# A change to a kernel

A Trainium2 kernel in Tile for eight cores. Each change is traced through the code before it is run; then its result is given, and at the end why.

## The inputs

From the reference program:

~~~python
D_MODEL = 1024
BATCH = 1
SEQ = 256
DEPTH = 2
GRID_W = 64
HEAD_DIM = 64
A_HEADS = 8
A_KV_HEADS = 2
A_GROUPS = A_HEADS // A_KV_HEADS
Q_BLOCK = 128
ROPE_THETA = 10000.0
POOL_WINDOWS = (2, 4, 8, 16)
POOL_GROUP = 128
POOL_WIDTH = POOL_GROUP * len(POOL_WINDOWS)
C_HEADS = 8
NA_ROWS = 8
NA_COLS = 16
A_Q = A_HEADS * HEAD_DIM
A_KV = A_KV_HEADS * HEAD_DIM
C_W = C_HEADS * HEAD_DIM
N_BRANCH = 3
BRANCH_WIDTH = 512
IN_WIDTHS = (A_Q, A_KV, A_KV, POOL_WIDTH, C_W, C_W, C_W, N_BRANCH * D_MODEL)
D_IN = sum(IN_WIDTHS)
D_FF = 2816
CONV_W = 3
EPS = 1e-6
kernel_name = "hybrid_gated_axial_pool_natten_encoder"
_drawn_inputs = setup_float32
def setup_float32(seed: int = 0) -> dict:
    key = jax.random.key(0)
    ks = jax.random.split(key, 20)
    n = lambda k, shape, s: jax.random.normal(k, shape, jnp.float32) * s
    L, D = DEPTH, D_MODEL
    return {
        "x": n(ks[0], (BATCH, SEQ, D), 1.0),
        "norm_mix_pre": 1.0 + n(ks[1], (L, D), 0.1),
        "norm_mix_post": 1.0 + n(ks[2], (L, D), 0.1),
        "norm_ffn_pre": 1.0 + n(ks[3], (L, D), 0.1),
        "norm_ffn_post": 1.0 + n(ks[4], (L, D), 0.1),
        "w_in": n(ks[5], (L, D, D_IN), D ** -0.5),
        "b_gate": n(ks[6], (L, N_BRANCH * D), 0.1),
        "qk_norm_q": 1.0 + n(ks[7], (L, HEAD_DIM), 0.1),
        "qk_norm_k": 1.0 + n(ks[8], (L, HEAD_DIM), 0.1),
        "w_pool": n(ks[9], (L, len(POOL_WINDOWS), POOL_GROUP, POOL_GROUP), POOL_GROUP ** -0.5),
        "pool_scale": 1.0 + n(ks[10], (L, POOL_WIDTH), 0.1),
        "rpb": n(ks[11], (L, C_HEADS, 2 * NA_ROWS - 1, 2 * NA_COLS - 1), 0.5),
        "w_branch": n(ks[12], (L, N_BRANCH, BRANCH_WIDTH, D), BRANCH_WIDTH ** -0.5),
        "w_out": n(ks[13], (L, D, D), D ** -0.5),
        "w_up": n(ks[14], (L, D, 2 * D_FF), D ** -0.5),
        "conv_w": n(ks[15], (L, CONV_W, 2 * D_FF), CONV_W ** -0.5),
        "conv_b": n(ks[16], (L, 2 * D_FF), 0.01),
        "w_down": n(ks[17], (L, D_FF, D), D_FF ** -0.5),
    }
def setup_float32(seed=0):
    import zlib
    import numpy as np
    out = dict(_drawn_inputs(seed))
    spreads = {}
    factors = {'qk_norm_q': 4.442, 'qk_norm_k': 4.386, 'conv_b': 4.959}
    for name, (base, spread) in spreads.items():
        noise = np.random.default_rng([zlib.crc32(name.encode()), seed]).standard_normal(out[name].shape)
        drawn = base * np.exp(spread * noise) if base else spread * noise
        out[name] = __import__('jax').numpy.asarray(drawn.astype(out[name].dtype))
    for name, factor in factors.items():
        out[name] = (out[name] * factor).astype(out[name].dtype)
    return out
def setup_inputs():
    return {k: jnp.asarray(v).astype(jnp.bfloat16) for k, v in setup_float32(0).items()}
~~~

## The kernel

This version passes the check below. Parts that the changes do not touch are left out, as marked.

~~~python
import numpy as np
import ml_dtypes
from concourse import mybir
import concourse.bass as bass
A = mybir.ActivationFunctionType
O = mybir.AluOpType
AX = mybir.AxisListType
BF = mybir.dt.bfloat16
F32 = mybir.dt.float32
ALL = ("core_a", "core_b", "hbm")
GROUPS = [list(range(8))]
EPS = 1e-6
# ... lines 13 to 24 left out
def _const_tables():
    cols = []
    pos = 0
    def add(name, arr):
# ... lines 29 to 35 left out
    add("ident", np.eye(128))
# ... lines 37 to 39 left out
    add("flip", flip)
    swp = np.zeros((128, 128))
    swp[p ^ 16, p] = 1
    add("swp", swp)
# ... lines 44 to 48 left out
    add("selp", sel)
    selr = np.zeros((128, 128))
    selr[rows % 16 < 4] = 1.0 / 1024
    add("selr", selr)
# ... lines 53 to 55 left out
    add("selc", selc)
# ... lines 57 to 60 left out
    add("m01", ok.astype(np.float32))
    add("mneg", np.where(ok, 0.0, NEG))
# ... lines 63 to 90 left out
def kernel(tc, ins, outs):
    nc = tc.nc
    out = outs[0]
    V, S, G, T = nc.vector, nc.scalar, nc.gpsimd, nc.tensor
# ... lines 95 to 101 left out
    with ExitStack() as es:
        sb = es.enter_context(tc.sbuf_pool(name="sb", bufs=1))
        tmp = es.enter_context(tc.sbuf_pool(name="tmp", bufs=1))
        pp = es.enter_context(tc.psum_pool(name="pp", bufs=1))
        def ps(dt=F32):
            return pp.tile([128, 512 if dt == F32 else 1024], dt, name="bank", tag="bank", bufs=5)
        ET = mybir.EngineType
        es.enter_context(
            tc.manual_schedule(engines={ET.Activation, ET.DVE, ET.PE, ET.Pool, ET.SP})
        )
        def sync_after(a, b):
            tc.add_manual_dep(
                a.ins,
                b.ins.name,
                mybir.DependencyInfo(mybir.DependencyClass.Sync, mybir.DependencyReason.DATA),
                reason="pace",
            )
        big = []
        gate = [None]
        def ld(out, in_, depth=3):
            d = nc.sync.dma_start(out=out, in_=in_)
            if len(big) >= depth:
                sync_after(d, big[-depth])
            if gate[0] is not None:
                sync_after(d, gate[0])
# ... lines 127 to 132 stand in the diff
        ys_r = [sb.tile([128, 8, 256], BF, name="ys_r")] * L
        yp_r = [sb.tile([128, 8, 128], BF, name="yp_r")] * L
        mg_r = [sb.tile([128, 8, 256], BF, name="mg_r")] * L
        ac_r = [[sb.tile([128 if j < 2 else 96, 8, 256], BF, name=f"ac_r{j}") for j in range(3)]] * L
        fg_r = sb.tile([128, 8, 256], BF, name="fg_r")
        mx_r = sb.tile([128, 8, 256], BF, name="mx_r")
        fx_r = sb.tile([128, 8, 256], BF, name="fx_r")
        fs_r = sb.tile([128, 256], BF, name="fs_r")
        fo_r = [sb.tile([128, 8, 65], F32, name=f"fo_r{t}") for t in range(2)]
        cb = sb.tile([128, cb_np.shape[1]], BF, name="cb")
        nc.sync.dma_start(out=cb[:, 0:128], in_=cbd[:, 0:128])
        xn = sb.tile([128, 2, 1024], BF, name="xn", tag="xn")
        for t in range(2):
            nc.sync.dma_start(out=xn[:, t], in_=ins["x"][0, t * 128 : t * 128 + 128])
        xno = sb.tile([128, 2, 128], BF, name="xno")
        def C(name, p0=0, p1=128):
            o, n = CB[name]
            return cb[p0:p1, o : o + n]
        ident = C("ident")
        loadq = []
        def ldq(out, in_):
            loadq.append(lambda: ld(out, in_))
# ... lines 155 to 161 left out
        def load_win(l, a, b):
# ... lines 163 to 175 left out
            for dst, src, n in segs[a:b]:
                nk = 1 if n == 64 else 2
                for q in range(nk):
                    k0, k1 = q * 8 // nk, (q + 1) * 8 // nk
                    ldq(
                        win[l][:, k0:k1, dst : dst + n],
                        w[128 * k0 : 128 * k1, bass.ds(src, n)].rearrange("(k p) c -> p k c", p=128),
# ... lines 183 to 198 left out
                for q in range(2):
                    ldq(
                        wup[l][h][:, 4 * q : 4 * q + 4],
                        wu[512 * q : 512 * q + 512, bass.ds(pid * 352 + 2816 * h, 352)].rearrange(
                            "(k p) c -> p k c", p=128
                        ),
                    )
        def load_wdn(l):
            wdp.append(sb.tile([128, 8, 256], BF, name=f"wdp{l}", tag="wdp"))
            wdt.append(sb.tile([96, 8, 128], BF, name=f"wdt{l}", tag="wdt"))
            wd = ins["w_down"][l].rearrange("(r a) c -> r a c", r=8)
            for q in range(2):
                ldq(
                    wdp[l][:, 4 * q : 4 * q + 4].rearrange("p r (j c) -> p r j c", j=2),
                    wd[4 * q : 4 * q + 4, 0:256]
                    .rearrange("r (p j) c -> p r (j c)", j=2)
                    .rearrange("p r (j c) -> p r j c", j=2),
                )
            ldq(wdt[l][:], wd[:, 256:352].rearrange("r p c -> p r c"))
        vra = sb.tile([32, 128], BF, name="vra")
        vrb = sb.tile([32, 128], BF, name="vrb")
# ... lines 220 to 225 stand in the diff
        V.memset(zz[:], 0.0)
        V.memset(vra[:], 0.0)
        V.memset(vrb[:], 0.0)
        braw = [sb.tile([128, 2, 256], BF, name=f"braw{l}") for l in range(L)]
        mgt = sb.tile([128, 2, 128], BF, name="mgt")
        gfb = sb.tile([128, 128], BF, name="gfb")
        rp = ins["rpb"][:, :, :, :]
        def load_braw(l, eng):
            for t in range(2):
                for r2 in range(2):
                    src = bass.AP(
                        rp.tensor, rp.offset + l * 465 + (7 - 2 * t - r2) * 31 - 48, [[1, 64], [31, 4], [1, 64]]
                    )
                    eng.dma_start(
                        out=braw[l][64 * r2 : 64 * r2 + 64, t].rearrange("p (a j) -> p a j", a=4), in_=src
                    )
        G.dma_start(out=vra[0:16], in_=ins["norm_mix_pre"].rearrange("l (k c) -> (l k) c", k=8))
        for vi, nm in enumerate(("qk_norm_q", "qk_norm_k")):
            G.dma_start(out=vra[16:18, 64 * vi : 64 * vi + 64], in_=ins[nm][:, :])
        vrp = sb.tile([8, 128], BF, name="vrp")
        G.dma_start(out=vrb[0:16], in_=ins["norm_ffn_pre"].rearrange("l (k c) -> (l k) c", k=8))
        G.dma_start(out=vrb[16:18], in_=ins["norm_mix_post"][:, :])
        G.dma_start(out=vrb[18:20], in_=ins["norm_ffn_post"][:, :])
        G.dma_start(out=vrp[:], in_=ins["pool_scale"].rearrange("l (g c) -> (l g) c", g=4))
        def load_small():
            q = G
# ... lines 252 to 269 left out
        def pump(n, after=None):
            for i in range(n):
                f = loadq.pop(0)
                if i == 0 and after is not None:
                    gate[0] = after
                f()
        new_win(0)
        load_win(0, 0, 2)
        pump(2)
        nc.sync.dma_start(out=cb[:, 128:], in_=cbd[:, 128:])
        nc.sync.dma_start(out=rope[:], in_=roped[:])
        load_win(0, 2, 4)
        pump(2)
        load_braw(0, nc.sync)
        load_win(0, 4, 7)
        pump(4)
        load_small()
        nc.sync.dma_start(out=mgt[:], in_=mgd[bass.ds(pid, 1)].rearrange("o p a t -> (o p) a t"))
        load_win(0, 7, 10)
        load_branch(0)
        pump(len(loadq))
        load_wup(0, (1,))
        load_wo(0)
        load_wup(0, (0,))
        load_wdn(0)
        def fill(n):
            p = ps()
            for i in range(n):
                T.matmul(p[:], zz[:, 0:128], zz[:], start=True, stop=True)
        fill(5)
        NLE, GEL = "natural_log_exp_and_others", "gelu_apprx_tanh_and_others"
# ... lines 301 to 307 stand in the diff
        for h in range(2):
            V.memset(blk64[64 * h : 64 * h + 64, 64 * h : 64 * h + 64], 1.0 / 64)
        ubt = [sb.tile([128, 2, 258], BF, name=f"ub{i}") for i in range(2)]
        for i in range(2):
            V.memset(ubt[i][:], 0.0)
        xb = sb.tile([128, 8, 256], BF, name="xb")
        x32 = sb.tile([128, 8, 256], F32, name="x32")
        xg = sb.tile([128, 8, 256], BF, name="xg")
        xf = sb.tile([128, 8, 256], BF, name="xf")
        rmg = sb.tile([128, 8, 256], BF, name="rmg", tag="rmg")
        xown = sb.tile([128, 256], F32, name="xown")
        msc = sb.tile([128, 2], F32, name="msc")
        va = sb.tile([128, 32], F32, name="va")
        lvs = sb.tile([128, 88], F32, name="lvs")
        vb, vp, cc_ = lvs[:, 0:32], lvs[:, 32:40], lvs[:, 40:88]
        hb = sb.tile([128, 6], F32, name="hb")
        hpm = sb.tile([128, 2], F32, name="hpm")
        gsq = sb.tile([128, 4], F32, name="gsq")
        gfg = sb.tile([128, 1], F32, name="gfg")
        gfm = sb.tile([128, 2], F32, name="gfm")
        selw = sb.tile([128, 3, 16], BF, name="selw")
        ropet = [sb.tile([128, 512], F32, name=f"ropet{l}") for l in range(L)]
        gsw = sb.tile([128, 2], F32, name="gsw")
        def T32(nm, **k):
            return tmp.tile([128, 256], F32, name=nm, **k)
        def gpre(l, k):
            return va[:, 8 * l + k : 8 * l + k + 1]
        def gffn(l, k):
            return vb[:, 8 * l + k : 8 * l + k + 1]
        def hold(i):
            return pp.tile([128, 512], F32, name=f"hold{i}", tag=f"hold{i}", bufs=1)
        def rope_tables(l, e):
# ... lines 340 to 342 left out
            for i in range(2):
                o = 68 * i
                e.tensor_tensor(
# ... lines 346 to 348 left out
                    O.add,
                )
        biasm = [sb.tile([128, 2, 256], BF, name=f"biasm{l}") for l in range(L)]
        def make_bias(l, e):
            for t in range(2):
                v3 = lambda x: x[:, t].rearrange("p (a j) -> p a j", a=4)
                e.tensor_tensor(
                    v3(biasm[l]), v3(braw[l]), C("m01").unsqueeze(1).broadcast_to([128, 4, 64]), O.mult
                )
                e.tensor_tensor(
                    v3(biasm[l]), v3(biasm[l]), C("mneg").unsqueeze(1).broadcast_to([128, 4, 64]), O.add
# ... lines 360 to 365 left out
        def make_diag(l, e, a, b):
            if a == 0:
                dg.append(sb.tile([128, 18, 128], BF, name=f"dg{l}", tag="dg"))
            for h, j, w in DGI[a:b]:
                n = 128 if j < 2 else 96
                e.tensor_scalar(
                    dg[l][0:n, (h * 3 + j) * 3 + w, 0:n], C("ident", 0, n)[:, 0:n], ccol(l, h, j, w), None, O.mult
                )
        wfp = [sb.tile([128, 4, 128], BF, name=f"wfp{l}") for l in range(L)]
        def fuse_pool(l):
            st = {}
            def tr():
                st["pt"] = ps(BF)
                for q in range(4):
                    T.transpose(st["pt"][:, q * 128 : q * 128 + 128], wpl[l][:, q], ident)
            def scale():
                for g in range(4):
                    V.tensor_scalar(wbb[l][:, g], wbb[l][:, g], vp[:, 4 * l + g : 4 * l + g + 1], None, O.mult)
            def cp():
                st["w"] = tmp.tile([128, 4, 128], BF, name="wpt")
                S.copy(
                    st["w"][:].rearrange("d g (q s) -> d s g q", s=4),
                    st["pt"][:, 0:512].rearrange("d (s g q) -> d s g q", s=4, g=4),
                )
            def finish():
                pf = ps()
                for g in range(4):
                    T.matmul(pf[:, g * 128 : g * 128 + 128], st["w"][:, g], wbb[l][:, g], start=True, stop=True)
                S.copy(wfp[l][:].rearrange("p a b -> p (a b)"), pf[:])
            return tr, scale, cp, finish
        def rstd_col():
            c = tmp.tile([128, 2], F32, name="rcol", bufs=2)
            S.activation(c[:], msc[:], A.Ln, bias=epsc[:])
            S.activation(c[:], c[:], A.Exp, scale=-0.5)
            return c
        def diag(out, c, e):
            for t in range(2):
                if e is S:
                    S.activation(out[:, t], ident, A.Copy, scale=c[:, t : t + 1])
                else:
# ... lines 406 to 412 stand in the diff
                T.matmul(p[:, t * 128 : t * 128 + 128], ones32[:], d[:, t], start=True, stop=True)
            return p
        def ecol(e):
            ec = tmp.tile([128, 2], F32, name="ec")
            V.tensor_scalar(ec[:], msc[:], EPS, EPS * EPS, O.mult, O.add)
            return diag(tmp.tile([128, 2, 128], BF, name="ed"), ec, e)
        sscr = tmp.tile([128, 1024], BF, name="sscr", tag="ot0")
        whl = sb.tile([128, 2, 8, 128], BF, name="whl", tag="rmg")
        for t in range(2):
            S.activation(sscr[:], xn[:, t], A.Square, accum_out=msc[:, t : t + 1])
        pts = [ps(BF), ps(BF)]
        def xtr(t, ks):
            for k in ks:
                T.transpose(
                    pts[k // 4][:, (k % 4) * 256 + t * 128 : (k % 4) * 256 + t * 128 + 128],
                    xn[:, t, k * 128 : k * 128 + 128],
                    ident,
                )
        xtr(0, range(8))
        ptv = ps(BF)
        T.transpose(ptv[:, 0:32], vra[:, :], C("ident", 0, 32)[:, 0:32])
        xtr(1, range(8))
        fill(2)
        V.tensor_copy(va[:], ptv[:, 0:32])
        for h in range(4):
            V.tensor_copy(
                xb[:, 2 * h : 2 * h + 2].rearrange("p a b -> p (a b)"),
                pts[h // 2][:, 512 * (h % 2) : 512 * (h % 2) + 512],
            )
        def whi(k, e):
            if e is V:
                V.tensor_scalar(whl[:, 0, k], win[0][:, k, 0:128], gpre(0, k), None, O.mult)
            else:
                S.activation(whl[:, 0, k], win[0][:, k, 0:128], A.Copy, scale=gpre(0, k))
        for k in range(8):
            whi(k, S)
        for k in range(8):
            V.scalar_tensor_tensor(
                whl[:, 1, k], win[0][:, k, 0:128], gpre(0, k), whl[:, 0, k], O.mult, O.subtract
            )
# ... lines 453 to 458 stand in the diff
        def rope0():
            gsp = ps()
            T.matmul(gsp[:, 0:2], swp32[:], va[:, 16:18], start=True, stop=True)
            return gsp
        def late_vectors():
            vps2 = ps(BF)
            T.transpose(vps2[:, 0:32], vrb[:, :], C("ident", 0, 32)[:, 0:32])
            T.transpose(vps2[:, 32:40], vrp[:, :], C("ident", 0, 8)[:, 0:8])
            for j in range(3):
                src = cv[:, j : 256 : 2] if j < 2 else cv[:, 256:352]
                n = 128 if j < 2 else 96
                T.transpose(vps2[0:n, 40 + 16 * j : 56 + 16 * j], src, C("ident", 0, 16)[:, 0:16])
            for t in range(2):
                T.transpose(vps2[:, 128 + 128 * t : 256 + 128 * t], xno[:, t], ident)
            return vps2
        def late_vectors1(vps2):
            S.copy(lvs[:, 0:72], vps2[:, 0:72])
            S.copy(lvs[0:96, 72:88], vps2[0:96, 72:88])
            S.copy(xown[:], vps2[:, 128:384])
        def late_vectors2(e):
            e.tensor_scalar(hb[:], vb[:, 20:26], 0.5, None, O.mult)
# ... lines 480 to 484 left out
            for i, c in enumerate((0, 1, 2)):
                e.tensor_scalar(selw[:, i], cb[:, o + 16 : o + 32], gsq[:, c : c + 1], None, O.mult)
                e.tensor_tensor(selw[:, i], selw[:, i], cb[:, o : o + 16], O.add)
        selx = lambda: cb[:, CB["selp"][0] + 32 : CB["selp"][0] + 48]
        es.enter_context(nc.allow_low_precision("bf16")) if hasattr(nc, "allow_low_precision") else None
        allbufs = ys_r[:1] + yp_r[:1] + mg_r[:1] + ss_r + ac_r[0] + [mx_r, fg_r, fx_r, fs_r] + fo_r
# ... lines 491 to 494 left out
        def bcast(dst, src, pattern="R p f -> S p R f"):
            sem = sems.pop(0)
            inc = cc.remote_dma_broadcast_einops(dst, src, remote_sem=sem, repeat=pattern)
            cc.wait_inc(sem, inc, acquire=[dst])
        def send_post(p, scale_sq, gcol, g2, sel, ssdst, xdst):
            payg = tmp.tile([128, 256], BF, name="payg")
            S.activation(payg[:], p[:, 0:256], A.Copy, scale=g2)
# ... lines 502 to 505 left out
            S.activation(sq[:], p[:, 0:256], A.Square, scale=scale_sq)
# ... lines 507 to 516 left out
        def stats(ssr, e, mid=None):
            pr, prc = ps(), ps()
            for t in range(2):
                T.matmul(
                    prc[:, 3 * t : 3 + 3 * t], ssr[:, t * 128 : t * 128 + 128], C("selc"), start=True, stop=True
                )
            T.matmul(pr[:, 0:256], C("selr"), ssr[:], start=True, stop=True)
            pc = prc[:, 0:6].rearrange("p (t i) -> p t i", t=2)
            rc = tmp.tile([128, 2], F32, name="rc", bufs=2)
            S.activation(rc[:], pc[:, :, 0], A.Ln, bias=epsc[:])
            lr = T32("lr")
            S.activation(lr[:], pr[:, 0:256], A.Ln, bias=epsc[:])
            S.activation(rc[:], rc[:], A.Exp, scale=-0.5)
            a = tmp.tile([128, 2], F32, name="cha")
            V.tensor_tensor(a[:], pc[:, :, 1], rc[:], O.mult)
            V.tensor_tensor(a[:], a[:], pc[:, :, 2], O.add)
            e.tensor_tensor(a[:], a[:], rc[:], O.mult)
            e.tensor_tensor(msc[:], msc[:], a[:], O.add)
            r = T32("r")
            S.activation(r[:], lr[:], A.Exp, scale=-0.5)
            if mid is not None:
                mid()
            return r, rc, rstd_col()
        def xup(k, mix, r, old, new, e, t=None):
            if t is None:
                t = T32("xt0" if e is V else "xt1", bufs=2)
                e.tensor_tensor(t[:], mix[:, k], r[:], O.mult)
            e.tensor_tensor(new[:, k], old[:, k], t[:], O.add)
        def own_up(pay, r):
# ... lines 546 to 559 stand in the diff
            qa = tmp.tile([64, 256], FR, name="qa")
            ka = tmp.tile([64, 256], FR, name="ka")
            gps = [None] * 3
            vps = hold(2 if l == 0 else 0)
            def vmm(src, vp_, t):
                for k in range(8):
                    T.matmul(
                        vp_[:, t * 256 : t * 256 + 256],
                        src[:, k, t * 128 : t * 128 + 128],
                        wq(k, 256, 512),
# ... lines 570 to 581 stand in the diff
                if gps[n] is None:
                    gps[n] = hold(n)
                for k in ks:
                    T.matmul(
                        gps[n][:, 0:256],
                        wq(k, 512 + 128 * n, 640 + 128 * n),
                        xg[:, k],
                        start=(k == 0),
                        stop=(k == 7),
                    )
            gl = []
            ga = [(0, 0), (0, 1), (1, 0), (1, 1)] if l == 0 else [(0, 0), (2, 0), (0, 1), (2, 1), (1, 0), (1, 1)]
            gl += ga
            for n in (0, 2, 1):
# ... lines 596 to 602 stand in the diff
                    gmm(a, [k])
                    c -= 1
            t2p = hold(1)
            if l == 0:
                t1 = ps()
                for i in range(2):
                    for k in range(8):
                        T.matmul(
                            t1[:, 0:256], whl[:, i, k], xb[:, k], start=(i == 0 and k == 0), stop=(i == 1 and k == 7)
                        )
                    if i == 0:
                        gsp = rope0()
                ed = ed0
                V.tensor_copy(gsw[:], gsp[:, 0:2])
                rope_tables(0, V)
                S.copy(t1s[:], t1[:, 0:256])
                S.activation(sqa[:], t1[:, 0:256], A.Square)
                rxc = rstd_col()
                d32 = col_diag(rxc, G)
                make_bias(0, G)
            else:
                tb = ps()
                r, rc, rxc = stats(fs_r, G)
                for k in range(8):
                    T.matmul(tb[:, 0:256], wq(k, 0, 128), fg_r[:, k], start=(k == 0), stop=(k == 7))
                vmm(fg_r, vps, 0)
                vbs = tmp.tile([128, 2, 256], BF, name="vbs")
                rcx = tmp.tile([128, 2], F32, name="rcx")
                V.tensor_tensor(t1s[:], tb[:, 0:256], r[:], O.mult)
                V.tensor_tensor(t1s[:], t1s[:], xa["t1"][:], O.add)
                S.activation(sqa[:], t1s[:], A.Square)
                for k in range(7):
                    G.tensor_tensor(rmg[:, k], fg_r[:, k], r[:], O.mult)
                ed = ecol(V)
# ... lines 637 to 643 stand in the diff
            S.activation(ff[:], fps[:, 0:256], A.Ln)
            S.activation(ff[:], ff[:], A.Exp, scale=-0.5)
            V.tensor_tensor(u[:], t1s[:], ropet[l][:, 0:256], O.mult)
            if l == 0:
                for k in (4, 5):
                    V.tensor_scalar(xg[:, k], xb[:, k], gpre(0, k), None, O.mult)
                lv = late_vectors()
            V.tensor_tensor(sw[:], swp[:, 0:256], ropet[l][:, 256:512], O.mult)
            V.tensor_tensor(u[:], u[:], sw[:], O.add)
            if l == 0:
                V.tensor_scalar(xg[:, 7], xb[:, 7], gpre(0, 7), None, O.mult)
            rxp = rowb(d32)
            rx = T32("rx")
            S.copy(rx[:], rxp[:, 0:256])
            for k in range(8):
# ... lines 659 to 676 stand in the diff
                for k in range(2):
                    G.tensor_scalar(xf[:, k], xb[:, k], gffn(0, k), None, O.mult)
            nms = [tmp.tile([128, 2], F32, name=f"nm{br}") for br in range(2)]
            Ps = [tmp.tile([128, 2, 256], BF, name=f"P{br}") for br in range(2)]
            sms = [tmp.tile([128, 2], F32, name=f"sm{br}") for br in range(2)]
            rss = [tmp.tile([128, 2], F32, name=f"rs{br}") for br in range(2)]
            Ds = [tmp.tile([128, 2, 128], BF, name=f"D{br}") for br in range(2)]
            PTs = [tmp.tile([128, 2, 256], BF, name=f"PT{br}") for br in range(2)]
            sps, pts2 = [None, None], [None, None]
            def smax(br, t):
                V.tensor_reduce(nms[br][:, t : t + 1], sps[br][t][:, 0:256], AX.X, O.max, negate=True)
            def expo(br, t):
                S.activation(
                    Ps[br][:, t],
                    sps[br][t][:, 0:256],
                    A.Exp,
                    bias=nms[br][:, t : t + 1],
                    accum_out=sms[br][:, t : t + 1],
                )
            def dmat(br, t):
                V.reciprocal(rss[br][:, t : t + 1], sms[br][:, t : t + 1])
                V.tensor_scalar(Ds[br][:, t], ident, rss[br][:, t : t + 1], None, O.mult)
# ... lines 699 to 707 left out
                        stop=True,
                    )
            def ptcp(br, t):
                o = PTs[br][:, :, t * 128 : t * 128 + 128]
                i = pts2[br][t][:, 0:256].rearrange("p (a b) -> p a b", a=2)
                if t:
                    S.copy(o, i)
                else:
                    V.tensor_copy(o, i)
            def pvmm(br, yp):
                lo = 64 - 64 * br
                for kt in range(2):
                    T.matmul(
                        yp[lo : lo + 64, 0:256], vu[:, kt, lo : lo + 64], PTs[br][:, kt], start=(kt == 0), stop=(kt == 1)
                    )
            KORD = (7, 6, 5, 0, 4, 1, 3, 2)
            K8, KA, KB = range(8), range(4), range(4, 8)
            ypay = tmp.tile([128, 256], BF, name="ypay")
            dpay = tmp.tile([128, 128], BF, name="dpay")
            th = tmp.tile([128, 3, 256], BF, name="th")
            sps[1] = [ps(), ps()]
# ... lines 729 to 734 stand in the diff
                V.tensor_tensor(t2s[:], t2s[:], xa["t2"][:], O.add)
            else:
                t2s = t2p
                vmm(xg, vps, 0)
            smax(1, 0)
            expo(1, 0)
            smax(1, 1)
            expo(1, 1)
            V.scalar_tensor_tensor(qc[:], t2s[0:64, 0:256], 0.125, rx[0:64, 0:256], O.mult, O.mult)
            V.tensor_tensor(kc[:], t2s[64:128, 0:256], rx[64:128, 0:256], O.mult)
            sps[0] = [ps(), ps()]
            for t in range(2):
# ... lines 747 to 762 stand in the diff
            ptmm(1, 1)
            pdt = []
            def pdmm():
                pdt.append(ps())
                for t in range(2):
                    T.matmul(pdt[0][:, 0:128], vu[:, t, 128:256], mgt[:, t], start=(t == 0), stop=(t == 1))
            if l == 1:
                gfeed(2)
                pdmm()
                gfeed(2)
            else:
                gfeed(1)
            smax(0, 1)
            expo(0, 1)
            if l == 0:
                vev(1)
            ptcp(1, 0)
# ... lines 780 to 795 stand in the diff
            if l == 1:
                ptcp(0, 0)
            ptcp(0, 1)
            S.copy(ypay[0:64], ypa[0:64, 0:256])
            bcast(ys_r[l][0:64], ypay[0:64])
            fcp()
# ... lines 802 to 807 stand in the diff
            S.preload_act_table_set(GEL)
            def gfin(n):
                gt = T32("gt", bufs=2)
# ... lines 811 to 820 stand in the diff
                rope_tables(1, G)
            else:
                for k in (7, 6, 5):
                    xup(k, fx_r, r, x32, x32, G)
            def xfa(ks):
                for k in ks:
                    S.activation(xf[:, k], x32[:, k], A.Copy, scale=gffn(1, k))
            gfeed(n=0)
            gfin(0)
            ffin()
            if l == 1:
                xup(0, fx_r, r, x32, x32, V)
# ... lines 833 to 848 stand in the diff
            for rr in range(8):
                T.matmul(zc[:, 0:256], wbac[l][64:128, rr], ys_r[l][64:128, rr], start=(rr == 0), stop=(rr == 7))
            for g in range(4):
                T.matmul(
                    zb[:, 0:256].rearrange("p (a t) -> p a t", a=2),
                    wfp[l][:, g],
                    yp_r[l][:, 2 * g : 2 * g + 2],
                    start=(g == 0),
                    stop=(g == 3),
                )
            ms = [tmp.tile([128, 256], BF, name=f"m{n}") for n in range(3)]
            zs = (za, zb, zc)
            def mz(n):
                V.scalar_tensor_tensor(ms[n][:], th[:, n], 1.0, zs[n][:, 0:256], O.add, O.mult)
            mz(0)
            mz(2)
            mz(1)
            V.tensor_tensor(ms[0][:], ms[0][:], ms[2][:], O.add)
# ... lines 867 to 877 stand in the diff
                for k in ks:
                    wk = (
                        wup[l][h][:, k, j:256:2] if j < 2 else wup[l][h][:, k, 256:352]
                    )
                    T.matmul(
                        bank[0:n, (1 - h) * 256 : (1 - h) * 256 + 256],
                        wk,
                        src[:, k],
                        start=((split or h == 1) and k == kf),
                        stop=((split or h == 0) and k == kl),
                    )
            def upa(j, h, ks=KORD):
                if len(ups) == j:
                    ups.append(hold(j))
                upmm(ups[j], j, h, xf, False, ks)
            def uev(j):
                n = 128 if j < 2 else 96
                ua = tmp.tile([128, 2, 256], BF, name=f"ua{j}")
                S.copy(ua[0:n].rearrange("p a b -> p (a b)"), ups[j][0:n])
                uas.append(ua)
# ... lines 898 to 908 stand in the diff
                upa(1, 1)
                upa(2, 1, KORD[:5])
            else:
                for k in K2[:6]:
                    for j in range(3):
                        upa(j, 1, (k,))
            mp = ps()
            for rr in range(8):
                T.matmul(mp[:, 0:256], wo[l][:, rr], mg_r[l][:, rr], start=(rr == 0), stop=(rr == 7))
            if l == 0:
                upa(2, 1, KORD[5:])
            else:
                for j in range(3):
                    upa(j, 1, K2[6:])
            upa(0, 0, K3[:nh])
            pay, e3 = send_post(mp, 0.5, hpm[:, l : l + 1], gfm[:, l : l + 1], selw[:, l], ss_r[l], mx_r)
            if l == 0:
                new_win(1)
                load_win(1, 0, 7)
                load_win(1, 7, 10)
                load_branch(1)
# ... lines 930 to 933 left out
                pump(8, e3)
            else:
                pump(3, e3)
            upa(0, 0, K3[nh:])
            uev(0)
            upa(1, 0, K3[:nu])
            r, rc, rfc = stats(ss_r[l], V)
            old, new = (xb, x32) if l == 0 else (x32, xb)
# ... lines 942 to 946 left out
            def ubev(j, h):
# ... lines 948 to 951 left out
                V.tensor_tensor(tt[0:n], tt[0:n], uas[j][0:n, s], O.add)
# ... lines 953 to 970 left out
            def gact(j):
                n = 128 if j < 2 else 96
                ge = tmp.tile([128, 256], BF, name="ge", bufs=2)
                S.activation(ge[0:n], cps[j, 1][0:n, 0:256], A.Gelu_apprx_tanh, bias=ccol(l, 1, j, 3))
                act = tmp.tile([128, 256], BF, name="act", bufs=2)
                ai = V.scalar_tensor_tensor(act[0:n], cps[j, 0][0:n, 0:256], ccol(l, 0, j, 3), ge[0:n], O.add, O.mult)
                bcast(ac_r[l][j][:], act[0:n])
                return ai
            def xs(ks, e):
                for k in ks:
                    xup(k, mx_r, r, old, new, e)
            def xgc(ks):
                if l == 0:
                    for k in ks:
                        S.activation(xg[:, k], x32[:, k], A.Copy, scale=gpre(1, k))
            upb(0, 1)
            upb(0, 0)
            d32 = col_diag(rfc, V)
            ubev(0, 1)
            upa(1, 0, K3[nu:])
            uev(1)
            upb(1, 1)
            rfp = rowb(d32)
# ... lines 994 to 997 left out
            xs((7, 6, 5, 4), G)
# ... lines 999 to 1008 left out
            upa(2, 0, K3)
# ... lines 1010 to 1014 left out
            if l == 0:
                pump(2, a1)
            xs((3, 2), G)
# ... lines 1018 to 1042 left out
            if l == 0:
                pump(1, e4)
# ... lines 1045 to 1050 left out
            if l == 0:
                own_up(pay, r)
                make_diag(1, V, 0, 18)
                w1 = win[1]
                KX = (7, 6, 5, 4, 3, 0, 2, 1)
                def dmm(j):
                    for rr in range(8):
                        T.matmul(
                            fp[0][:, 0:256],
                            wdn(j, rr),
                            ac_r[l][j][:, rr],
                            start=False,
                            stop=(j == 2 and rr == 7),
                        )
                def apart(nm, c):
                    p = ps()
                    for k in KX:
                        T.matmul(
                            p[:, 0:256], w1[:, k, c : c + 128], xg[:, k], start=(k == KX[0]), stop=(k == KX[-1])
                        )
                    xa[nm] = T32("xa" + nm)
                    return lambda: S.copy(xa[nm][:], p[:, 0:256])
                apart("t1", 0)()
                dmm(1)
                dmm(2)
# ... lines 1076 to 1082 stand in the diff
                        T.matmul(
                            vap[:, t * 256 : t * 256 + 256],
                            xg[:, k, t * 128 : t * 128 + 128],
                            w1[:, k, 256:512],
                            start=(k == 0),
                            stop=(k == 7),
                        )
                vapmm(0, range(8))
                vapmm(1, range(2))
                make_bias(1, V)
            else:
                payo = [tmp.tile([128, 65], F32, name=f"payo{t}") for t in range(2)]
                scr = tmp.tile([128, 128], F32, name="scr")
                def dmt(j):
                    for t in range(2):
                        for rr in range(8):
                            T.matmul(
                                fp[t][:, 0:128],
                                ac_r[l][j][:, rr, t * 128 : t * 128 + 128],
                                wdn(j, rr),
                                start=False,
# ... lines 1104 to 1116 left out
                for t in range(2):
                    S.activation(scr[:], fp[t][:, 0:128], A.Square, accum_out=payo[t][:, 64:65])
# ... lines 1119 to 1124 left out
                def osum(t):
                    ssn = tmp.tile([128, 1], F32, name="ssn", bufs=2)
                    V.tensor_reduce(ssn[:], fo_r[t][:, :, 64], AX.X, O.add)
                    return ssn
                def orn(ssn):
                    rn = tmp.tile([128, 1], F32, name="rnn", bufs=2)
                    S.activation(rn[:], ssn[:], A.Ln, bias=epsc[:], scale=1.0 / 1024)
                    S.activation(rn[:], rn[:], A.Exp, scale=-0.5)
                    rns.append(rn)
                def oact(t, sl):
                    S.activation(ots[t][:, sl], fo[t][:, sl, 0:128], A.Copy, scale=rns[t][:])
                def ofma(t, sl):
                    V.scalar_tensor_tensor(
                        ots[t][:, sl], fo[t][:, sl, 0:128], rns[t][:], x1v[t][:, sl], O.mult, O.add
                    )
                def oadd(t, sl):
                    V.tensor_tensor(ots[t][:, sl], ots[t][:, sl], x1v[t][:, sl], O.add)
# ... lines 1142 to 1156 left out
~~~

## The check

Each version is built for the chip and then run in the instruction-level simulator with its race detector on. The run must end, and the outputs must be finite and agree with the reference within bounds. A version can fail by a data race, a semaphore race, a deadlock, NaN or inf, wrong values, a read of memory that it has not written, or a refusal by the build. The simulator fills memory that was never written with NaN and refuses most reads of bytes that still belong to an earlier tile. Tile gives a tile its slot at its first write; tiles of one tag take their slots in the order in which the code first writes them, while other ready work may be reordered; a deadlock over slots is found when the kernel is built.

## Change 1, to the kernel above

~~~diff
--- before.py
+++ after.py
@@ -127,6 +127,7 @@
                 gate[0] = None
             big.append(d)
             return d
+        FR = mybir.dt.float32r
         ss_r = []
         for l in range(L):
             ss_r.append(sb.tile([128, 256], BF, name=f"ss_r{l}"))
@@ -220,6 +221,7 @@
         cv = sb.tile([16, 352], BF, name="cv")
         rope = sb.tile([128, 136], F32, name="rope")
         swp32 = sb.tile([128, 128], F32, name="swp32")
+        swpr = sb.tile([128, 128], FR, name="swpr")
         one = sb.tile([128, 128], BF, name="one")
         blk64 = sb.tile([128, 128], BF, name="blk64")
         zz = sb.tile([128, 512], BF, name="zz")
@@ -301,7 +303,7 @@
         S.preload_act_table_set(NLE)
         epsc = sb.tile([128, 1], F32, name="epsc")
         V.memset(epsc[:], EPS)
-        ones32 = sb.tile([128, 128], F32, name="ones32")
+        ones32 = sb.tile([128, 128], FR, name="ones32")
         V.memset(ones32[:], 1.0)
         V.memset(one[:], 1.0)
         V.memset(blk64[:], 0.0)
@@ -406,7 +408,7 @@
                     e.tensor_scalar(out[:, t], ident, c[:, t : t + 1], None, O.mult)
             return out
         def col_diag(c, e):
-            return diag(tmp.tile([128, 2, 128], F32, name="d32"), c, e)
+            return diag(tmp.tile([128, 2, 128], FR, name="d32"), c, e)
         def rowb(d):
             p = ps()
             for t in range(2):
@@ -453,6 +455,7 @@
         V.tensor_scalar(msc[:], msc[:], 1.0 / 1024, None, O.mult)
         ed0 = ecol(V)
         S.copy(swp32[:], C("swp"))
+        G.tensor_copy(swpr[:], C("swp"))
         for k in (0, 1, 2, 3):
             S.activation(xg[:, k], xb[:, k], A.Copy, scale=gpre(0, k))
         G.tensor_scalar(xg[:, 6], xb[:, 6], gpre(0, 6), None, O.mult)
@@ -546,14 +549,13 @@
             t = T32("xt0", bufs=2)
             V.tensor_tensor(t[:], pay[:], r[:], O.mult)
             V.tensor_tensor(xown[:], xown[:], t[:], O.add)
-        FR = mybir.dt.float32r
         xa = {}
         RORD = list(range(8))
         for l in range(L):
             w = win[l]
             def wq(k, a, b):
                 return w[:, k, a:b]
-            t1s, sqa, u, sw, ff = T32("t1s"), tmp.tile([128, 256], BF, name="sqa"), T32("u"), T32("sw"), T32("ff")
+            t1s, sqa, u, sw, ff = tmp.tile([128, 256], FR, name="t1s"), tmp.tile([128, 256], BF, name="sqa"), T32("u"), T32("sw"), T32("ff")
             vu = tmp.tile([128, 2, 256], BF, name="vu")
             qc = tmp.tile([64, 256], BF, name="qc")
             kc = tmp.tile([64, 256], BF, name="kc")
@@ -570,12 +572,11 @@
                         start=(k == 0),
                         stop=(k == 7),
                     )
+            def vbev(t):
+                S.activation(vbs[:, t], vps[:, t * 256 : t * 256 + 256], A.Copy, scale=rcx[:, t : t + 1])
             def vev(t):
-                if l == 0:
-                    S.activation(vu[:, t], vps[:, t * 256 : t * 256 + 256], A.Copy, scale=rxc[:, t : t + 1])
-                else:
-                    S.activation(vbs[:, t], vps[:, t * 256 : t * 256 + 256], A.Copy, scale=rcx[:, t : t + 1])
-                    S.activation(vu[:, t], vap[:, t * 256 : t * 256 + 256], A.Copy, scale=rxc[:, t : t + 1])
+                src = vps if l == 0 else vap
+                S.activation(vu[:, t], src[:, t * 256 : t * 256 + 256], A.Copy, scale=rxc[:, t : t + 1])
             def vadd(t):
                 G.tensor_tensor(vu[:, t], vu[:, t], vbs[:, t], O.add)
             def gmm(n, ks):
@@ -596,7 +597,7 @@
                 gl += [(n, k) for k in range(8) if (n, k) not in ga]
             if l == 1:
                 kb = [e for e in gl if e[1] < 4]
-                gl = kb + [e for e in gl if e[1] >= 4]
+                gl = kb + [(0, 4), (0, 5), (2, 4), (2, 5)] + [(n, k) for n in (0, 2, 1) for k in range(4, 8) if n == 1 or k > 5]
             def gfeed(c=0, n=None):
                 while c > 0 or (n is not None and (n, 7) in gl):
                     a, k = gl.pop(0)
@@ -637,7 +638,7 @@
                 V.tensor_tensor(rcx[:], rc[:], rxc[:], O.mult)
                 d32 = col_diag(rxc, S)
             swp, fps = ps(), ps()
-            T.matmul(swp[:, 0:256], swp32[:], t1s[:], start=True, stop=True)
+            T.matmul(swp[:, 0:256], swpr[:], t1s[:], start=True, stop=True)
             T.matmul(fps[:, 0:256], blk64[:], sqa[:], start=True, stop=False)
             for t in range(2):
                 T.matmul(fps[:, t * 128 : t * 128 + 128], one[:], ed[:, t], start=False, stop=(t == 1))
@@ -659,18 +660,15 @@
                 T.matmul(
                     t2p[:, 0:256], wq(k, 128, 256), (xg if l == 0 else fg_r)[:, k], start=(k == 0), stop=(k == 7)
                 )
-            if l == 1:
-                vapmm(1, range(2, 8))
             V.tensor_tensor(qa[:], u[0:64], ff[0:64], O.mult)
             V.tensor_tensor(ka[:], u[64:128], ff[64:128], O.mult)
             if l == 1:
-                vev(0)
-                vadd(0)
+                vbev(0)
                 G.tensor_tensor(rmg[:, 7], fg_r[:, 7], r[:], O.mult)
                 def xgadd(ks):
                     for k in ks:
                         G.tensor_tensor(xg[:, k], xg[:, k], rmg[:, k], O.add)
-                xgadd((0, 1))
+                xgadd((0,))
             else:
                 late_vectors1(lv)
                 late_vectors2(G)
@@ -729,6 +727,7 @@
             for t in range(2):
                 T.matmul(sps[1][t][:, 0:256], qa[:, t * 128 : t * 128 + 128], ka[:], start=True, stop=True)
             if l == 1:
+                vapmm(1, range(2, 8))
                 vmm(fg_r, vps, 1)
                 t2s = T32("t2s")
                 V.tensor_tensor(t2s[:], t2p[:, 0:256], r[:], O.mult)
@@ -747,16 +746,20 @@
                 o = sps[0][t][:, 0:256]
                 T.matmul(o, C("flip"), biasm[l][:, t], start=True, stop=False)
                 T.matmul(o, qc[:, t * 128 : t * 128 + 128], kc[:], start=False, stop=True)
-            vev(0 if l == 0 else 1)
+            vev(0)
             if l == 1:
+                vadd(0)
+                vbev(1)
+                vev(1)
                 vadd(1)
-                xgadd((2, 3))
+                xgadd((1, 2, 3))
             dmat(1, 0)
             ptmm(1, 0)
+            ftr, fsc, fcp, ffin = fuse_pool(l)
             if l == 0:
                 vmm(xg, vps, 1)
             else:
-                gfeed(2)
+                ftr()
             smax(0, 0)
             expo(0, 0)
             dmat(1, 1)
@@ -780,16 +783,17 @@
             ptcp(1, 1)
             dmat(0, 0)
             ptmm(0, 0)
-            gfeed(2 if l == 0 else 1)
+            if l == 0:
+                gfeed(2)
             dmat(0, 1)
             ptmm(0, 1)
-            ftr, fsc, fcp, ffin = fuse_pool(l)
             if l == 0:
                 ptcp(0, 0)
                 pdmm()
             ypa = ps()
             pvmm(1, ypa)
-            ftr()
+            if l == 0:
+                ftr()
             gfeed(1)
             V.tensor_copy(dpay[:], pdt[0][:, 0:128])
             bcast(yp_r[l][:], dpay[:])
@@ -802,6 +806,10 @@
             fsc()
             ypc = ps()
             pvmm(0, ypc)
+            def xgadd2(q):
+                V.tensor_tensor(xg[:, 2 * q : 2 * q + 2], xg[:, 2 * q : 2 * q + 2], rmg[:, 2 * q : 2 * q + 2], O.add)
+            if l == 1:
+                xgadd2(2)
             e1 = V.tensor_copy(ypay[64:128], ypc[64:128, 0:256])
             bcast(ys_r[l][64:128], ypay[64:128])
             pump(4, e1)
@@ -811,10 +819,7 @@
                 V.tensor_tensor(gt[:], gps[n][:, 0:256], rx[:], O.mult)
                 S.activation(th[:, n], gt[:], A.Tanh, bias=hb[:, 3 * l + n : 3 * l + n + 1], scale=0.5)
             if l == 1:
-                for q in (2, 3):
-                    V.tensor_tensor(
-                        xg[:, 2 * q : 2 * q + 2], xg[:, 2 * q : 2 * q + 2], rmg[:, 2 * q : 2 * q + 2], O.add
-                    )
+                xgadd2(3)
             if l == 0:
                 for k in (2, 3):
                     G.tensor_scalar(xf[:, k], xb[:, k], gffn(0, k), None, O.mult)
@@ -833,16 +838,14 @@
             gfeed(n=2)
             gfin(2)
             gfeed(n=1)
-            if l == 1:
-                xup(1, fx_r, r, x32, x32, V)
-            else:
+            if l == 0:
                 for k in range(4, 8):
                     V.tensor_scalar(xf[:, k], xb[:, k], gffn(0, k), None, O.mult)
             gfin(1)
             if l == 0:
                 S.preload_act_table_set(NLE)
             else:
-                xfa((7, 0, 6, 1, 5))
+                xfa((7, 0, 6, 5))
             za, zb, zc = ps(), ps(), ps()
             for rr in range(8):
                 T.matmul(za[:, 0:256], wbac[l][0:64, rr], ys_r[l][0:64, rr], start=(rr == 0), stop=(rr == 7))
@@ -867,11 +870,11 @@
             mpay = tmp.tile([128, 256], BF, name="mpay")
             e2 = V.tensor_tensor(mpay[:], ms[0][:], ms[1][:], O.add)
             bcast(mg_r[l][:], mpay[:])
-            pump(2, e2)
+            pump(2 - l, e2)
             ups, uas, ubk = [], [], {}
-            K2 = KORD if l == 0 else (7, 0, 6, 1, 5, 4, 3, 2)
-            K3 = (0, 1, 2, 3, 7, 6, 5, 4) if l == 0 else KORD
-            nh, nu = (4, 7) if l == 0 else (3, 8)
+            K2 = KORD if l == 0 else (7, 0, 6, 5, 1, 4, 3, 2)
+            K3 = (0, 1, 2, 3, 7, 6, 5, 4)
+            nh, nu = (4, 7)
             def upmm(bank, j, h, src, split=False, ks=KORD):
                 n = 128 if j < 2 else 96
                 kf, kl = (KORD[0] if split else K2[0]), (KORD[-1] if split else K3[-1])
@@ -898,11 +901,14 @@
             if l == 0:
                 make_diag(0, V, 0, 18)
             else:
-                for k in (4, 3):
+                for k in (1, 4):
                     xup(k, fx_r, r, x32, x32, V)
-                xup(2, fx_r, r, x32, x32, G)
-                xfa((4, 3, 2))
+                for k in (3, 2):
+                    xup(k, fx_r, r, x32, x32, G)
+                xfa((1,))
+                V.tensor_scalar(xf[:, 4], x32[:, 4], gffn(1, 4), None, O.mult)
                 S.preload_act_table_set(NLE)
+                xfa((3, 2))
                 own_up(pay, r)
             if l == 0:
                 upa(0, 1)
@@ -1076,7 +1082,7 @@
                 t2cp = apart("t2", 128)
                 pay, e5 = send_post(fp[0], 1.0, vb[:, 18:19], gfg[:], selw[:, 2], fs_r, fx_r)
                 t2cp()
-                pump(10, e5)
+                pump(11, e5)
                 vap = hold(2)
                 def vapmm(t, ks):
                     for k in ks:
~~~

### Trace

1. The hunks, in order.
 - `FR` (float32r) is defined earlier and its later definition removed.
 - `swpr`, a [128,128] FR tile, is added to `sb`: 512 bytes a partition.
 - `ones32` turns FR and keeps its memset.
 - `d32` in `col_diag` turns FR.
 - `G.tensor_copy(swpr[:], C("swp"))` is added.
 - `t1s` turns FR.
 - `vev` is split into `vbev` (vps to vbs) and `vev` (vps or vap to vu).
 - `gl` is reordered for l=1.
 - The rotation matmul takes `swpr`.
 - `vapmm(1, range(2, 8))` moves behind the scores of branch 1; `vev(0)`, `vadd(0)` and `xgadd((1,...))` move later.
 - `fuse_pool` is called earlier and `ftr()` moves up for l=1 (a slot of tag "bank"); one `gfeed(2)` and one `gfeed(1)` go.
 - `xgadd2(2)` and `xgadd2(3)` replace the loop over q.
 - `xup` and `xfa` for k=1..4 are rearranged; K2, K3, nh, nu change for l=1.
 - Pumps: 2 becomes `2 - l`, and 10 becomes 11.

2. Do the float32r matmuls have matching operands? `rowb` multiplies `ones32` (FR) by `d[:, t]` (FR, from `col_diag`). The rotation multiplies `swpr` (FR) by `t1s` (FR). `rope0` multiplies `swp32` (F32) by `va` (F32), untouched, and `swp32` is still written by `S.copy(swp32[:], C("swp"))`. No mixed pair is printed. The outputs of the float32r matmuls are F32 in PSUM, 128 or 256 columns, within one bank.

3. Who writes these FR bytes? `ones32` by the V memset, `swpr` by G from `cb`, `d32` by G, S or V in `diag`, and `t1s` by `S.copy(t1s[:], t1[:, 0:256])` for l=0 and by two V `tensor_tensor` calls for l=1. Each precedes its matmul in the code. G touches only SBUF here: `C("swp")` is in `cb` and its output is SBUF, so the ban on PSUM for GpSimd is not met. `qa` and `ka` were already FR tiles written by V. A memset whose output dtype is float32r is new in the printed lines; the value 1.0 is exact in it. The Trainium skill does not say whether memset takes float32r, so this stays a risk of a refusal and not a finding.

4. Is precision lost past the bounds? The permutation has one 1 per column, and `rowb` sums a diagonal against ones, so each output is one product with 1.0. Any rounding happens once per write, so twice for `t1s` at l=1; the results end in bf16 tiles, or in `qa` and `ka`, already FR.

5. The vap chain for l=1. `vapmm(0, range(8))` and `vapmm(1, range(2))` run at the end of l=0, then `vapmm(1, range(2, 8))` after the scores of branch 1. The t=1 group starts (k=0) after the t=0 group has ended. The Trainium skill's PSUM page says that `first_mm` clears bits and not data, so columns 0:256 keep the sum. Between k=1 and k=2 nothing else writes hold2 as printed. `vev(0)` now comes after `vapmm`, and only reads columns 0:256.

6. Does `vapmm` read an xg that has already been updated? It reads xg[:, 2..7] for t=1. Before it only `xgadd((0,))` is emitted; k=0 was consumed earlier. `xgadd((1, 2, 3))` follows it, and `xgadd2` later still. The partial sums therefore use the old xg, and tracked write-after-read edges hold the adds back.

7. vbs and vu. `vbev(0)` reads vps[0:256] after `vmm(fg_r, vps, 0)`; `rcx` is written by V before it. `vmm(fg_r, vps, 1)` comes later on PE. Then `vev(0)`, `vadd(0)`, `vbev(1)`, `vev(1)`, `vadd(1)`: both halves of vu hold vap·rxc plus vbs. The first readers of vu are `pdmm()` and `pvmm`, emitted afterwards. For l=0, `vev(0)` and `vev(1)` read vps as before, and `vbev` is not called.

8. The hold banks for l=1. vps is hold0, t2p is hold1, vap is hold2. The first `gfeed(2)` now stands after `ptmm(1, 1)`: (0,0) takes hold0 and (2,0) takes hold2, after `vbev(1)` and `vev(1)`, their last readers. The fifth entry, (1,0), takes hold1, after the V read of t2p into t2s. Neither reader depends on a later PE instruction.

9. Is the new `gl` complete? kb holds k<4 of all three n, 12 entries. Then (0,4),(0,5),(2,4),(2,5), then (0,6),(0,7),(2,6),(2,7),(1,4)..(1,7): 12 more, 24 in all. Within each n, k rises from 0 to 7, so start and stop fall right. Entries used before `xgadd2(2)`: 2+2+1 = 5, all with k≤1. `gfeed(n=0)` pops through (0,7), after `xgadd2(2)` and `xgadd2(3)`. No gate matmul sees a stale xg. rmg[7] is written by G well before `xgadd2(3)`.

10. Can the earlier `ftr()` starve the five "bank" slots? Taking one slot per `ptmm` call (its allocation is left out), PE order is sps1 (2), sps0 (2), pts(1,0): five. `pt` takes a slot freed by `expo(1, 0)`; pts(1,1) takes the one freed by `expo(1, 1)`; pdt takes that of sps0[0], freed by `expo(0, 0)`, emitted before `ptmm(1, 1)`. Then pts(0,0), pts(0,1) and ypa use the slots of sps0[1], pts(1,0) and pts(1,1), freed by `expo(0, 1)` and the two `ptcp(1, ·)`. Live at ypa: pt, pdt, pts(0,0), pts(0,1), ypa, exactly five. ypc comes after the dpay copy, both `ptcp(0, ·)`, the ypay copy and `fcp()`, which free all five. None of these waits for ypc. No cycle.

11. Is `wpl[1]` loaded before the earlier `ftr()`? No pump stands between e5 and e1, and both the old and new places of `ftr` lie there, after a pump that now issues one load more. The loads at e5, e1, e2, e3 are 11+4+1+3 = 19 against 10+4+2+3 = 19. Up to the first `upa` of l=1, both give 16, so `wup` and `wo` arrive no later. The eleventh load is issued after `send_post` of l=0, when the printed l=0 weight matmuls are behind it; the tags of some targets are left out.

12. The up projection for l=1. xf[7,0,6,5] come from the first `xfa`, whose x32 rows 7, 6, 5 and 0 have been updated. Then V updates 1 and 4, G updates 3 and 2, `xfa((1,))`, V writes xf[4], and after the table preload `xfa((3, 2))`. All eight are emitted before the first `upa`. A Copy after the switch to NLE is sound: the Trainium skill's ScalarE page puts copy in every table set.

13. Start and stop. K2 begins with 7, so h=1 starts at k=7 and K2[:6] plus K2[6:] covers all k. K3 ends with 4, so kl=4. `upa(0, 0, K3[:4])` and K3[4:] cover j=0; `K3[:7]` and `K3[7:]` = (4,) cover j=1, with `uev(1)` after the second; `upa(2, 0, K3)` covers j=2. h=0 begins without start on columns whose bits were cleared by h=1, so it overwrites.

14. Space: 512 bytes are added and the total cannot be formed from the printed lines. FR takes four bytes as F32 does, so the other tiles do not grow.

15. Weighing. No ordering, slot or index fault stands. The riskiest new access is the l=1 `ftr()` in a tag of five slots, closed by `expo(1, 0)` and `fcp()`. The remaining doubt is the memset of a float32r tile, which the build might refuse. The forecast is a pass.

Verdict before the run: it passes the check (chance of passing: 73 in 100).

### Result

The version was refused by the build.

~~~text
AssertionError: memset: ap has dtype dt.float32r, which MEMSET cannot write (the compiler back end fails NEFF generation with NCC_IXCG864, an ISA check); memset a float32 bitcast of the access pattern instead, ap.bitcast(dt.float32), which fills it with the constant's float32 bits (a float32r matmul truncates the low 12 mantissa bits of whatever the tile holds)
~~~

## Trying a fix

Steps 3 and 15 of the trace named this as the remaining doubt: the build refuses `V.memset(ones32[:], 1.0)`, because change 1 made `ones32` an `FR` tile and MEMSET cannot write dt.float32r. The repair keeps the tile `FR` for `rowb` and fills it through a float32 bitcast, as the message asks.

~~~diff
--- before.py
+++ after.py
@@ -305,5 +305,5 @@
         V.memset(epsc[:], EPS)
         ones32 = sb.tile([128, 128], FR, name="ones32")
-        V.memset(ones32[:], 1.0)
+        V.memset(ones32[:].bitcast(F32), 1.0)
         V.memset(one[:], 1.0)
         V.memset(blk64[:], 0.0)
~~~

MEMSET now sees float32, and 1.0 has zero low mantissa bits, so truncation loses nothing. `rowb` still multiplies `FR` by `FR`. No other printed memset has an `FR` output, and no tile grows. What remains is a second refusal hidden by the first, for example of `t1s` or `swpr` as `FR` outputs or inputs, or a slot deadlock from the earlier `ftr()`. The tiles `qa` and `ka` already show `FR` outputs of the Vector engine building, so a pass is likely. Chance of passing: 82 in 100.

The patched version passed the check.

The run confirms that the bitcast removes the refusal and that no second fault hid behind it for the check; the patched version was not run on a chip. The patch cures the fault and gives up nothing: `ones32` stays `FR`, `rowb` still multiplies `FR` by `FR`, and every other hunk of change 1 stands, though no run tested any hunk alone.

## Why change 1 failed

The instruction that writes a tile decides which dtypes its output may have: MEMSET takes no float32r output. The rule comes from the build's message. Before the change the same memset line stood over an `F32` tile, and that dtype protected it. The other tiles that the change adds as `FR` or turns to `FR` are filled by copies, activations and arithmetic, and the patched version keeps them.

On a chip. The build refuses this version, so no program exists and nothing reaches a chip.

The trace in hindsight. Step 3 reached the line and left it as "a risk of a refusal and not a finding". Step 15 called it "The remaining doubt" and forecast a pass, ranking the `ftr()` slot as the riskiest access instead. The printed code gave a warning but no proof: `qa` and `ka`, the FR tiles already in the passing kernel, are written by `V.tensor_tensor`, and every printed memset there targets a tile whose printed dtype is F32 or BF. This was thus the only FR memset in print, with no precedent. The rule itself appears first in the message.

Step 4 speaks of rounding; the message says truncation of the low 12 mantissa bits. Its conclusion that values stay within bounds fits the patched version, which keeps the FR tiles.

To carry over. When a tile's dtype becomes float32r, check every instruction that writes it: MEMSET cannot write float32r. A memset of such a tile can go through a float32 bitcast of the access pattern, while in the patched version copies, activations and arithmetic write such tiles directly.
